# Pre-norm sum of squares moved to the Pool engine, earlier weight splits at layer boundaries, three-bank input transposes, and reordered forget-gate setup

A Trainium2 kernel in raw Bass, reviewed for correctness before it was run.

## The reference

~~~python
import jax, jax.numpy as jnp
from jax import lax
import numpy as np
D_MODEL = 1024
BATCH = 1
SEQ = 512
DEPTH = 2
CHUNK = 64
N_MIXERS = 2
N_HEADS = 16
HEAD_DIM = D_MODEL // N_HEADS
D_FF = 4 * D_MODEL
CONV_WIDTH = 31
Q_BLOCK = 128
RMS_EPS = 1e-6
LN_EPS = 1e-5
MASK_VALUE = -1e30
N_CONV_LAYERS = (DEPTH + 1) // 2
N_ATTN_LAYERS = DEPTH // 2
kernel_name = "hybrid_conformer_conv_fox_sqrelu_sandwich"
def rmsnorm(x, g):
    xf = x.astype(jnp.float32)
    y = xf * lax.rsqrt(jnp.mean(jnp.square(xf), axis=-1, keepdims=True) + RMS_EPS)
    return (y * g.astype(jnp.float32)).astype(x.dtype)
def layernorm(x, g, b):
    xf = x.astype(jnp.float32)
    mu = jnp.mean(xf, axis=-1, keepdims=True)
    var = jnp.mean(jnp.square(xf - mu), axis=-1, keepdims=True)
    y = (xf - mu) * lax.rsqrt(var + LN_EPS)
    return (y * g.astype(jnp.float32) + b.astype(jnp.float32)).astype(x.dtype)
def conformer_conv(h, pw1_w, pw1_b, dw_w, dw_b, ln_g, ln_b, pw2_w, pw2_b):
    a = h @ pw1_w + pw1_b
    u, gate = jnp.split(a, 2, axis=-1)
    u = u * jax.nn.sigmoid(gate)
    y = lax.conv_general_dilated(
        u, dw_w[:, None, :],
        window_strides=(1,),
        padding=((CONV_WIDTH - 1, 0),),
        dimension_numbers=("NWC", "WIO", "NWC"),
        feature_group_count=D_MODEL) + dw_b
    y = layernorm(y, ln_g, ln_b)
    y = jax.nn.silu(y)
    return y @ pw2_w + pw2_b
def forgetting_attention(h, w_in, b_f, w_o):
    B, S, _ = h.shape
    proj = h @ w_in
    q = proj[..., :D_MODEL]
    k = proj[..., D_MODEL:2 * D_MODEL]
    v = proj[..., 2 * D_MODEL:3 * D_MODEL]
    f_logit = proj[..., 3 * D_MODEL:].astype(jnp.float32) + b_f.astype(jnp.float32)
    log_f = jax.nn.log_sigmoid(f_logit)
    F = jnp.cumsum(log_f, axis=1).transpose(0, 2, 1)
    def heads(t):
        return t.reshape(B, S, N_HEADS, HEAD_DIM).transpose(0, 2, 1, 3)
    q, k, v = heads(q), heads(k), heads(v)
    n_blocks = S // Q_BLOCK
    qb = q.reshape(B, N_HEADS, n_blocks, Q_BLOCK, HEAD_DIM).transpose(2, 0, 1, 3, 4)
    Fq = F.reshape(B, N_HEADS, n_blocks, Q_BLOCK).transpose(2, 0, 1, 3)
    kpos = jnp.arange(S)
    scale = HEAD_DIM ** -0.5
    def attend(args):
        q_blk, f_blk, blk = args
        qpos = blk * Q_BLOCK + jnp.arange(Q_BLOCK)
        s = jnp.einsum("bhqd,bhkd->bhqk", q_blk, k,
                       preferred_element_type=jnp.float32) * scale
        s = s + (f_blk[..., None] - F[:, :, None, :])
        s = jnp.where(kpos[None, :] <= qpos[:, None], s, MASK_VALUE)
        p = jax.nn.softmax(s, axis=-1)
        return jnp.einsum("bhqk,bhkd->bhqd", p.astype(v.dtype), v)
    o = lax.map(attend, (qb, Fq, jnp.arange(n_blocks)))
    o = o.transpose(1, 0, 3, 2, 4).reshape(B, S, D_MODEL)
    return o @ w_o
def sqrelu_mlp(h, w_up, w_down):
    return jnp.square(jax.nn.relu(h @ w_up)) @ w_down
def setup_inputs(seed: int = 0) -> dict:
    key = jax.random.key(seed)
    ks = jax.random.split(key, 20)
    f32 = jnp.float32
    D, H = D_MODEL, N_HEADS
    nrm = lambda k, shape, s: jax.random.normal(k, shape, f32) * s
    return {
        "x": jax.random.normal(ks[0], (BATCH, SEQ, D), f32),
        "g_mix_pre": 1.0 + nrm(ks[1], (DEPTH, D), 0.02),
        "g_mix_post": 1.0 + nrm(ks[2], (DEPTH, D), 0.02),
        "g_ffn_pre": 1.0 + nrm(ks[3], (DEPTH, D), 0.02),
        "g_ffn_post": 1.0 + nrm(ks[4], (DEPTH, D), 0.02),
        "conv_pw1_w": nrm(ks[5], (N_CONV_LAYERS, D, 2 * D), D ** -0.5),
        "conv_pw1_b": nrm(ks[6], (N_CONV_LAYERS, 2 * D), 0.02),
        "conv_dw_w": nrm(ks[7], (N_CONV_LAYERS, CONV_WIDTH, D), CONV_WIDTH ** -0.5),
        "conv_dw_b": nrm(ks[8], (N_CONV_LAYERS, D), 0.02),
        "conv_ln_g": 1.0 + nrm(ks[9], (N_CONV_LAYERS, D), 0.02),
        "conv_ln_b": nrm(ks[10], (N_CONV_LAYERS, D), 0.02),
        "conv_pw2_w": nrm(ks[11], (N_CONV_LAYERS, D, D), D ** -0.5),
        "conv_pw2_b": nrm(ks[12], (N_CONV_LAYERS, D), 0.02),
        "attn_w_in": nrm(ks[13], (N_ATTN_LAYERS, D, 3 * D + H), D ** -0.5),
        "attn_b_f": 1.0 + nrm(ks[14], (N_ATTN_LAYERS, H), 0.5),
        "attn_w_o": nrm(ks[15], (N_ATTN_LAYERS, D, D), D ** -0.5),
        "mlp_w_up": nrm(ks[16], (DEPTH, D, D_FF), D ** -0.5),
        "mlp_w_down": nrm(ks[17], (DEPTH, D_FF, D), D_FF ** -0.5),
    }
def reference(x, g_mix_pre, g_mix_post, g_ffn_pre, g_ffn_post,
              conv_pw1_w, conv_pw1_b, conv_dw_w, conv_dw_b, conv_ln_g, conv_ln_b,
              conv_pw2_w, conv_pw2_b, attn_w_in, attn_b_f, attn_w_o,
              mlp_w_up, mlp_w_down):
    for i in range(DEPTH):
        j = i // N_MIXERS
        h = rmsnorm(x, g_mix_pre[i])
        if i % N_MIXERS == 0:
            m = conformer_conv(h, conv_pw1_w[j], conv_pw1_b[j], conv_dw_w[j], conv_dw_b[j],
                               conv_ln_g[j], conv_ln_b[j], conv_pw2_w[j], conv_pw2_b[j])
        else:
            m = forgetting_attention(h, attn_w_in[j], attn_b_f[j], attn_w_o[j])
        x = x + rmsnorm(m, g_mix_post[i])
        h = rmsnorm(x, g_ffn_pre[i])
        x = x + rmsnorm(sqrelu_mlp(h, mlp_w_up[i], mlp_w_down[i]), g_ffn_post[i])
    return x
_drawn_inputs = setup_inputs
def setup_inputs(seed=0):
    import zlib
    import numpy as np
    out = dict(_drawn_inputs(seed))
    spreads = {}
    factors = {'g_mix_post': 2.866,
     'g_ffn_pre': 3.336,
     'g_ffn_post': 10.733,
     'conv_pw1_b': 3.153,
     'conv_ln_g': 2.83,
     'conv_ln_b': 3.283,
     'conv_pw2_b': 4.759}
    for name, (base, spread) in spreads.items():
        noise = np.random.default_rng([zlib.crc32(name.encode()), seed]).standard_normal(out[name].shape)
        drawn = base * np.exp(spread * noise) if base else spread * noise
        out[name] = __import__('jax').numpy.asarray(drawn.astype(out[name].dtype))
    for name, factor in factors.items():
        out[name] = (out[name] * factor).astype(out[name].dtype)
    return out
~~~

## The kernel before

This version passed the check below.

Parts that the change does not touch are left out, as marked.

~~~python
import concourse.bass as bass
from concourse import mybir
F32 = mybir.dt.float32
F32R = mybir.dt.float32r
ALU = mybir.AluOpType
ACT = mybir.ActivationFunctionType
ds = bass.ds
P = 128
D = 1024
S = 512
KB = D // P
TB = S // P
FF = 4 * D
HEADS = 16
HD = D // HEADS
PAIRS = HEADS // 2
W = 31
PADW = S + W + 1
PE_TAPS = 12
DVE_TAPS = W - PE_TAPS
WARM_SQ, WARM_ROOT, WARM_NORM = 4, 5, 13
MASK = 1e30
RMS_EPS = 1e-6
LN_EPS = 1e-5
# ... lines 25 to 27 left out
N_ATT = N_MLP0 + 16
N_WO = N_ATT + PAIRS
N_MLP1 = N_WO + 2
STEPS = N_MLP1 + 16
V_MIX_PRE, V_MIX_POST, V_FFN_PRE, V_FFN_POST = 0, 2, 4, 6
V_PW1B, V_DWB, V_LNG, V_LNB, V_PW2B, V_DW = 8, 10, 11, 12, 13, 14
V_ROWS = V_DW + W
ST_PRE = ("pre0", "pre1", "pre2", "pre3")
ST_POST = ("post0", "post1", "post2", "post3")
ST_VAR = "var"
NTH = {name: n + 1 for n, name in enumerate(
    ["pre0", "var", "post0", "pre1", "post1", "pre2", "post2", "pre3", "post3"])}
RINV_NTH = {name: n + 1 for n, name in enumerate(["pre0", "pre1", "pre2", "pre3"])}
SEQ = [("P", 0), ("P", 1), ("S", 0), ("S", 1), ("V", 0), ("P", 2), ("S", 2), ("S", 3), ("P", 3),
# ... lines 42 to 45 left out
PARTS_OF_P = 12
def build(nc, x, g_mix_pre, g_mix_post, g_ffn_pre, g_ffn_post, conv_pw1_w, conv_pw1_b, conv_dw_w,
# ... lines 48 to 51 left out
    nc.alloc_sbuf_tensor("slab", [P, (nc.sbuf_usable_end - nc.sbuf_base - 256) // 4], F32)
    def put(name, shape, dt, where=None):
        n = 4
        for s in shape[1:]:
# ... lines 56 to 105 left out
    causal = put("causal", [P, S], F32, aa)
    ab, ac = [aa[0]], [aa[0]]
    pThi = put("pThi", [P, TB, S], F32R, aa)
    pTlo = put("pTlo", [P, TB, S], F32R, aa)
    wfhi = put("wfhi", [P, KB, P], F32R, ab)
    wflo = put("wflo", [P, KB, P], F32R, ab)
    Fhi = put("Fhi", [P, S], F32R, aa)
    fwork = put("fwork", [P, 7, S], F32, ac)
    FZ, FB, FABS, FEXP, FLN, FLOG, FCUM = range(7)
    assert aa[0] <= at[0], (aa[0], at[0])
    tmp = put("tmp", [P, 4, S], F32)
    sumsq = put("sumsq", [P, S], F32)
    rinv = put("rinv", [P, S], F32)
    vec = put("vec", [P, KB, V_ROWS], F32)
    ident = put("ident", [P, P], F32)
# ... lines 121 to 132 left out
    psum = nc.alloc_psum_tensor("psum", [P, 8, 512], F32)
    STAT, SCORE, TRP, OUTP = 6, 4, (6, 3), 7
    sem_names = (
        "x_loaded0 x_loaded1 x_loaded2 x_loaded3 vec_loaded wf_loaded raw0 raw1 consts zeroed "
        "vt_done vec_ready xt_done xt_copied "
        "w_hi0 w_hi1 w_ready0 w_ready1 unit0 unit1 "
        "h_hi h_ready p_sq p_sum stat root irms_done spread bcast rinv_done "
        "m_done m_sq m_sum m_zero t1_done x_done "
        "glu_t glu_g glu_s glu_u u_hi u_ready dw_hi dw_lo diag conv_done tap acc y_done y_sum y_zero "
        "mean c_sub c_sq c_sum c_nrm c_silu c_hi c_ready "
        "up_evac up_sq up_hi a_ready dn_evac "
        "wf_zero wf_hi wf_ready f_done f_z f_b f_abs f_exp f_ln f_log f_cum f_hi f_lo f_rows f_base f_ready sel "
        "pr_evac q_hi q_ready k_hi k_ready vtr v_hi v_ready "
        "sc_done sc_seen sc_evac ex_done rc_done p_ready t_done p_hi pt_ready pv_done o_hi o_ready "
        "out_tr out_copied stored"
    ).split()
    s = {n: nc.alloc_semaphore(n) for n in sem_names}
    raw = (s["raw0"], s["raw1"])
# ... lines 151 to 168 left out
    with nc.Block() as block:
        @block.sync
        def _(sp):
# ... lines 172 to 185 left out
            for c in range(4):
                cols = slice(c * 2 * P, (c + 1) * 2 * P)
                sp.dma_start(xin[:, :, cols], xr[:, :, cols]).then_inc(s[f"x_loaded{c}"], 16)
            rows = [(V_MIX_PRE, 2, g_mix_pre), (V_MIX_POST, 2, g_mix_post), (V_FFN_PRE, 2, g_ffn_pre),
                    (V_FFN_POST, 2, g_ffn_post),
# ... lines 191 to 208 left out
            for i in range(2):
                for r in range(2):
                    load(N_PW2 + i, r, by_rows(conv_pw2_w[0], r, (2 * i + r) * 2 * P))
            def mlp_loads(l, n0):
                for half in range(2):
                    with sp.Fori(0, 4) as i:
# ... lines 215 to 238 left out
        def _(pool):
# ... lines 240 to 244 left out
            g.memset(eps[:, 1:2], LN_EPS).then_inc(s["consts"], 1)
            pool.wait_ge(s["consts"], 1)
            g.affine_select(out=ident[:, :], in_=ident[:, :], compare_op=ALU.not_equal, fill=1.0, base=0,
                            pattern=[[-1, P]], channel_multiplier=1).then_inc(s["consts"], 1)
            g.memset(upad[:, :, :], 0.0).then_inc(s["consts"], 1)
            g.memset(onehot[:, :], 0.0).then_inc(s["sel"], 1)
            for q in range(4):
                pool.wait_ge(s["sel"], q + 1)
                g.affine_select(out=onehot[:, :], in_=onehot[:, :], compare_op=ALU.not_equal, fill=1.0,
                                base=-32 * q, pattern=[[-1, HEADS]],
                                channel_multiplier=1).then_inc(s["sel"], 1)
            def y_total(j):
                pool.wait_ge(s["y_done"], j + 1)
                pool.wait_ge(s["y_sum"], j + 1)
                yb = blk(y, j)
                g.tensor_tensor(sumsq[:, :], sumsq[:, :], yb, ALU.add).then_inc(s["y_sum"], 1)
            pool.wait_ge(s["rinv_done"], 1)
            g.memset(sumsq[:, :], 0.0).then_inc(s["y_sum"], 1)
            with pool.Fori(0, KB) as i:
                y_total(i)
            pool.wait_ge(unit[1], 2 * (N_MLP0 + 15) + 4)
            g.memset(wfhi[:, :, :].bitcast(F32), 0.0).then_inc(s["wf_zero"], 1)
            g.memset(wflo[:, :, :].bitcast(F32), 0.0).then_inc(s["wf_zero"], 1)
            pool.wait_ge(s["wf_loaded"], 80)
            pool.wait_ge(s["wf_zero"], 2)
            wsrc = wfraw[:, :, :]
            for q in range(4):
                g.tensor_copy(wfhi[:, :, 32 * q:32 * q + HEADS], wsrc).then_inc(s["wf_hi"], 1)
                pool.wait_ge(s["wf_hi"], q + 1)
                g.tensor_tensor(wflo[:, :, 32 * q:32 * q + HEADS], wsrc,
                                wfhi[:, :, 32 * q:32 * q + HEADS].bitcast(F32),
                                ALU.subtract).then_inc(s["wf_ready"], 1)
            g.memset(kzhi[:, :, :].bitcast(F32), 0.0).then_inc(s["f_base"], 1)
            g.memset(kzlo[:, :, :].bitcast(F32), 0.0).then_inc(s["f_base"], 1)
            g.memset(rhsF[:, :].bitcast(F32), 1.0).then_inc(s["f_base"], 1)
            g.memset(lhsB[:, :], 1.0).then_inc(s["f_base"], 1)
            g.memset(causal[:, :], 0.0).then_inc(s["f_base"], 1)
            pool.wait_ge(s["f_base"], 5)
            g.affine_select(out=causal[:, S - P:S], in_=causal[:, S - P:S], compare_op=ALU.is_ge,
                            fill=MASK, base=0, pattern=[[-1, P]],
                            channel_multiplier=1).then_inc(s["f_base"], 1)
            pool.wait_ge(s["f_rows"], 4)
            def head_rows(h, hh):
                oh = onehot[:, h:h + 1] if isinstance(h, int) else onehot[:, ds(h, 1)]
                g.tensor_tensor(lhsF[:, hh, :], lhsB[:, :], oh.broadcast_to([P, S]),
                                ALU.mult).then_inc(s["f_ready"], 1)
            pool.wait_ge(s["sel"], 5)
            for hh in range(2):
                head_rows(hh, hh)
            with pool.Fori(1, PAIRS) as p:
                for hh in range(2):
                    pool.wait_ge(s["sc_done"], 8 * p + (4 * hh - 4))
                    head_rows(2 * p + hh, hh)
        @block.tensor
        def _(pe):
            pe.sem_inc(unit[0], 2)
            pe.sem_inc(unit[1], 2)
            pe.sem_inc(s["t_done"], 8)
            pe.sem_inc(s["pv_done"], 1)
            def product(bank, u, kb, xhi, xlo, start, stop, cols=None):
                o = psum[:, bank, :]
                pe.matmul(o, whi[:, u, kb, :], xhi, start=start, stop=False)
# ... lines 307 to 310 left out
            def keep_warm(n, bank=OUTP):
                for _ in range(n):
                    pe.matmul(psum[:, bank, 0:P], ones[:, :], ones[:, :], start=True, stop=True)
            def first_step(n, ready, count, v=None):
                for u in range(4):
# ... lines 316 to 319 left out
                        product(u, u, kb, hhi[:, kb, :], hlo[:, kb, :], kb == 0, False)
                pe.wait_ge(ready, count + KB)
                for u in range(4):
                    for kb in (KB - 2, KB - 1):
                        mm = product(u, u, kb, hhi[:, kb, :], hlo[:, kb, :], False, kb == KB - 1)
                    mm.then_inc(unit[u // 2], 1)
                    if v is not None and u == 0:
                        pre_columns(v)
                    if v is not None and u == 2:
                        broadcast(NTH[ST_PRE[v]])
            def whole_unit(n, u, xh=hhi, xl=hlo):
                weights(n, u)
                for kb in range(KB):
                    mm = product(u, u, kb, xh[:, kb, :], xl[:, kb, :], kb == 0, kb == KB - 1)
                mm.then_inc(unit[u // 2], 1)
            def columns(src, first, last):
                for q in range(TB):
                    mm = pe.matmul(psum[:, STAT, q:q + 1], src[:, q * P:(q + 1) * P], ones[:, 0:1],
                                   start=first and q == 0, stop=last, skip_group_check=True)
                return mm
            def broadcast(idx):
                pe.wait_ge(s["spread"], idx)
                pe.matmul(psum[:, STAT, :], ones[:, :], tmp[:, 0, :], start=True,
                          stop=True).then_inc(s["bcast"], 1)
            def pre_columns(v):
                pe.wait_ge(s["p_sum"], KB * (v + 1))
                columns(sumsq, True, True).then_inc(s["stat"], 1)
            def post_stat(b):
                keep_warm(WARM_SQ)
                pe.wait_ge(s["m_sum"], 7 * b + 9)
                columns(sumsq, True, False)
                pe.wait_ge(s["m_sq"], KB * (b + 1))
                columns(tmp[:, 3, :], False, True).then_inc(s["stat"], 1)
                keep_warm(WARM_ROOT)
                broadcast(NTH[ST_POST[b]])
# ... lines 355 to 357 left out
            for k in range(KB):
                t = pe.transpose(psum[:, 7, k * V_ROWS:(k + 1) * V_ROWS], vrows[0:V_ROWS, k * P:(k + 1) * P],
                                 ident[0:V_ROWS, 0:V_ROWS])
            t.then_inc(s["vt_done"], 1)
            for k in range(KB):
                pe.wait_ge(s[f"x_loaded{k // 2}"], 16)
                if k >= 2:
                    pe.wait_ge(s["xt_copied"], k - 1)
                for q in range(TB):
                    t = pe.transpose(psum[:, 4 + k % 2, q * P:(q + 1) * P], xin[:, q, k * P:(k + 1) * P],
                                     ident[:, :])
                t.then_inc(s["xt_done"], 1)
            def conv(j, r):
                pe.wait_ge(s["u_ready"], j + 1)
                pe.wait_ge(s["diag"], j + 1)
                if not (isinstance(j, int) and j < 2):
                    pe.wait_ge(s["y_done"], j - 1)
                o = psum[:, 4 + r, :]
# ... lines 376 to 393 left out
            pe.matmul(psum[:, STAT, :], ones[:, :], sumsq[:, :], start=True,
                      stop=True).then_inc(s["mean"], 1)
            for k in range(KB):
                pe.wait_ge(s["c_sq"], k + 1)
# ... lines 398 to 407 left out
            post_stat(0)
            def mlp(l, n0, v, b):
                for half in range(2):
                    q = 2 * l + half
# ... lines 412 to 440 left out
            for u in range(2):
                weights(N_ATT, u)
            pe.wait_ge(w_ready[1], 2 * N_ATT + 2)
            pe.wait_ge(s["wf_ready"], 4)
            def gate_product(kb):
                o = psum[:, 3, :]
# ... lines 447 to 455 left out
            for kb in (KB - 2, KB - 1):
                mm = gate_product(kb)
            mm.then_inc(s["f_done"], 1)
            pre_columns(2)
            for u in range(3):
# ... lines 461 to 463 left out
                if u == 0:
                    broadcast(NTH[ST_PRE[2]])
            def attention(p, project, fill=None):
                for what, i in SEQ:
                    hh, j = i // 4, i % 4
                    if what == "S":
# ... lines 470 to 472 left out
                        if j == 0:
                            pe.wait_ge(s["f_ready"], 2 * p + (hh + 1))
                        pe.wait_ge(s["sc_evac"], 8 * p + (i + 1))
                        n = P * (j + 1)
# ... lines 477 to 481 left out
                        pe.matmul(o, qlo[:, qb], kzhi[:, hh, 0:n], start=False,
                                  stop=True).then_inc(s["sc_done"], 1)
                    if what == "V":
                        pe.wait_ge(s["pr_evac"], 3 * p + 6)
# ... lines 486 to 534 left out
            for u in range(3):
                product(u, u, KB - 1, ohi[:, KB - 1, :], olo[:, KB - 1, :], False,
                        True).then_inc(unit[u // 2], 1)
            whole_unit(N_WO, 3, ohi, olo)
            for u in range(4):
# ... lines 540 to 552 left out
        def _(act):
            a = nc.scalar
            def split_hi(n, u, single=False):
                r, c = u // 2, u % 2
                act.wait_ge(raw[r], 32 * n + 32)
# ... lines 558 to 562 left out
            def square(src, k, sem_in, count, sem_free, free, sem_out):
                act.wait_ge(sem_in, count)
                if free is not None:
                    act.wait_ge(sem_free, free)
                a.activation(tmp[:, 2 + k % 2, :], src, ACT.Square).then_inc(sem_out, 1)
            def pre_norm(v, row, x_sem, x_count, also=None):
                for k in range(KB):
                    act.wait_ge(x_sem, x_count + k + 1)
                    a.activation(hhi[:, k, :], xT[:, k, :], ACT.Identity,
                                 scale=vcol(row, k)).then_inc(s["h_hi"], 1)
                    square(xT[:, k, :], k, x_sem, x_count + k + 1, s["p_sum"],
                           KB * v + k - 1 if KB * v + k > 1 else None, s["p_sq"])
                    if also:
                        also(k)
            def root(idx, e=0, bank=STAT):
                if idx == ST_VAR:
                    act.wait_ge(s["c_sum"], KB)
                else:
                    act.wait_ge(s["stat"], NTH[idx] - (NTH[idx] > NTH[ST_VAR]))
                a.activation(rms[:, :], psum[:, bank, 0:TB], ACT.Sqrt, scale=1.0 / D,
                             bias=eps[:, e:e + 1]).then_inc(s["root"], 1)
# ... lines 584 to 628 left out
            for k in range(KB):
# ... lines 630 to 635 left out
                a.activation(hhi[:, k, :], tmp[:, k % 2, :], ACT.Copy).then_inc(s["c_hi"], 1)
            def mixer_out(n0, b, dst, bias_row):
                for i in range(2):
                    for u in range(4):
                        k = 4 * i + u
                        done(n0 + i, u)
                        if bias_row is None:
                            e = a.activation(dst[:, k, :], psum[:, u, :], ACT.Copy)
                        else:
# ... lines 645 to 649 left out
                        if k < KB - 1:
                            split_hi(n0 + i + 1, u)
                root(ST_POST[b])
                split_hi(n0 + 2, 3)
            fetch_table(2, ACT.Sqrt)
            mixer_out(N_PW2, 0, m, V_PW2B)
            def mlp(l, n0, b, last):
                v = 1 if l == 0 else 3
                pre_norm(v, V_FFN_PRE + l, s["x_done"], KB * (b - 1))
                root(ST_PRE[v])
                keep_row(ST_PRE[v])
                for half in range(2):
                    q = 2 * l + half
                    def up(i):
                        for u in range(4):
                            act.wait_ge(s["up_sq"], 4 * i + (16 * q + u + 1))
                            a.activation(blk(ahi, 4 * i + u), tmp[:, 2 + u % 2, :],
                                         ACT.Copy).then_inc(s["up_hi"], 1)
                            split_hi(n0 + 8 * half + i + 1, u)
                    with act.Fori(0, 4) as i:
                        up(i)
                    nd = n0 + 8 * half + 4
                    def down(i):
                        for u in range(4):
                            if u >= 2:
                                f = u - 2
                                if half == 0:
                                    done(nd + i, u)
                                    a.activation(blk(m, 2 * i + f), psum[:, 4 + f, :],
                                                 ACT.Copy).then_inc(s["dn_evac"], 1)
                                else:
                                    square(blk(m, 2 * i + f), f, s["m_done"], 2 * i + (KB * b + f + 3),
                                           s["m_sum"], 2 * i + (7 * b + f + 1), s["m_sq"])
                            split_hi(nd + i + 1, u)
                    if half == 0:
                        with act.Fori(0, 4) as i:
                            down(i)
                        continue
# ... lines 688 to 696 left out
                    if not last:
                        split_hi_att(nx, 2)
            def split_hi_att(n, u):
                split_hi(n, u, single=u == 2)
            a.sem_inc(s["dn_evac"], 2)
            mlp(0, N_MLP0, 1, False)
            pre_norm(2, V_MIX_PRE + 1, s["x_done"], KB)
            root(ST_PRE[2])
            fetch_table(3, ACT.Exp)
            keep_row(ST_PRE[2])
            def q_hi(p):
                act.wait_ge(s["pr_evac"], 3 * p + 4)
                if not (isinstance(p, int) and p == 0):
                    act.wait_ge(s["sc_done"], 8 * p)
                a.activation(qhi[:, :], tmp[:, 0, :], ACT.Copy).then_inc(s["q_hi"], 1)
            def k_hi(p):
                act.wait_ge(s["pr_evac"], 3 * p + 5)
                for hh in range(2):
                    rows = slice(HD * hh, HD * hh + HD)
                    a.activation(kzhi[rows, hh, :], tmp[rows, 1, :], ACT.Copy).then_inc(s["k_hi"], 1)
            act.wait_ge(s["f_z"], 1)
            act.wait_ge(s["wf_loaded"], 80)
            a.activation(fwork[:, FABS, :], fwork[:, FZ, :], ACT.Abs, bias=bf[:, 0:1]).then_inc(s["f_abs"], 1)
            act.wait_ge(s["f_abs"], 1)
            a.activation(fwork[:, FEXP, :], fwork[:, FABS, :], ACT.Exp, scale=-1.0).then_inc(s["f_exp"], 1)
            act.wait_ge(s["f_exp"], 1)
            a.activation(fwork[:, FLN, :], fwork[:, FEXP, :], ACT.Ln, bias=1.0).then_inc(s["f_ln"], 1)
            q_hi(0)
            act.wait_ge(s["f_base"], 6)
            k_hi(0)
            act.wait_ge(s["f_cum"], 1)
            a.activation(Fhi[:, :], fwork[:, FCUM, :], ACT.Copy).then_inc(s["f_hi"], 1)
            act.wait_ge(s["f_hi"], 1)
            a.activation(rhsF[0:HEADS, :], Fhi[0:HEADS, :].bitcast(F32), ACT.Copy).then_inc(s["f_rows"], 1)
            a.activation(lhsB[64:64 + HEADS, :], Fhi[64:64 + HEADS, :].bitcast(F32), ACT.Copy,
                         scale=-1.0).then_inc(s["f_rows"], 1)
            fetch_table(4, ACT.Exp)
            for u in range(3):
                split_hi_att(N_ATT + 1, u)
            def attention(p, project, units):
                for what, i in SEQ:
                    hh, j = i // 4, i % 4
                    if what == "S":
                        act.wait_ge(s["sc_evac"], 8 * p + (i + 3))
# ... lines 741 to 781 left out
        def _(dve):
            d = nc.vector
            def split_lo(n, u, single=False):
                r, c = u // 2, u % 2
                dve.wait_ge(w_hi[r], 2 * n + (2 if single else 1 + c))
# ... lines 787 to 791 left out
            def h_lo(v, row, k):
                dve.wait_ge(s["h_hi"], KB * v + k + 1)
                d.scalar_tensor_tensor(hlo[:, k, :], xT[:, k, :], vcol(row, k), hhi[:, k, :].bitcast(F32),
                                       ALU.mult, ALU.subtract).then_inc(s["h_ready"], 1)
            def add_square(k, sem_in, count, sem_out, prev):
                dve.wait_ge(sem_in, count)
                if k == 0:
                    d.tensor_copy(sumsq[:, :], tmp[:, 2 + k % 2, :]).then_inc(sem_out, 1)
                else:
                    dve.wait_ge(sem_out, prev)
                    d.tensor_tensor(sumsq[:, :], sumsq[:, :], tmp[:, 2 + k % 2, :],
                                    ALU.add).then_inc(sem_out, 1)
            def inverse(idx):
                dve.wait_ge(s["root"], NTH[idx])
# ... lines 806 to 816 left out
            d.sem_inc(s["pr_evac"], 3)
            dve.wait_ge(s["vt_done"], 1)
            d.tensor_copy(flat(vec[:, :, :]), psum[:, 7, 0:KB * V_ROWS]).then_inc(s["vec_ready"], 1)
            for k in range(KB + 1):
                if k < KB:
                    dve.wait_ge(s["xt_done"], k + 1)
                    d.tensor_copy(xT[:, k, :], psum[:, 4 + k % 2, :]).then_inc(s["xt_copied"], 1)
                if k >= 1:
                    h_lo(0, V_MIX_PRE, k - 1)
                    add_square(k - 1, s["p_sq"], k, s["p_sum"], k - 1)
                if 1 <= k <= 4:
                    split_lo(0, k - 1)
            dve.wait_ge(s["dw_hi"], 1)
            d.tensor_tensor(dwlo[:, :, :], vec[:, :, V_DW + DVE_TAPS:V_DW + W], dwhi[:, :, :].bitcast(F32),
                            ALU.subtract).then_inc(s["dw_lo"], 1)
            inverse(ST_PRE[0])
            def tap(j, r, t):
# ... lines 834 to 836 left out
                if t == 0:
                    i = d.tensor_scalar(dst, src, vcol(V_DW, j), vcol(V_DWB, j), ALU.mult, ALU.add)
                elif t == 1:
                    i = d.tensor_scalar(dst, src, vcol(V_DW + 1, j), None, ALU.mult)
                else:
                    dve.wait_ge(s["tap"], g - 1)
                    i = d.scalar_tensor_tensor(dst, src, vcol(V_DW + t, j), dst, ALU.mult, ALU.add)
                i.then_inc(s["tap"], 1)
            def conv_block(n, r):
# ... lines 846 to 861 left out
                d.scalar_tensor_tensor(upad[:, r, W - 1:W - 1 + S], tmp[:, 2, :], vcol(V_PW1B, j),
                                       tmp[:, 1, :], ALU.add, ALU.mult).then_inc(s["glu_u"], 1)
                dve.wait_ge(s["glu_u"], j + 1)
                tap(j, r, 0)
# ... lines 866 to 876 left out
                dve.wait_ge(s["tap"], DVE_TAPS * (j + 1))
                d.tensor_tensor(acc1[:, :], acc1[:, :], blk(y, j), ALU.add).then_inc(s["acc"], 1)
                dve.wait_ge(s["acc"], j + 1)
                dve.wait_ge(s["conv_done"], j + 1)
# ... lines 881 to 889 left out
            for k in range(KB):
                d.scalar_tensor_tensor(y[:, k, :], psum[:, STAT, :], -1.0 / D, y[:, k, :], ALU.mult,
                                       ALU.add).then_inc(s["c_sub"], 1)
            inverse(ST_VAR)
            dve.wait_ge(s["bcast"], NTH[ST_VAR])
            for k in range(KB + 1):
# ... lines 896 to 898 left out
                if k >= 1:
                    dve.wait_ge(s["c_hi"], k)
                    d.tensor_tensor(hlo[:, k - 1, :], tmp[:, (k - 1) % 2, :], hhi[:, k - 1, :].bitcast(F32),
                                    ALU.subtract).then_inc(s["c_ready"], 1)
            def mixer_out(n0, b):
                for i in range(2):
                    for u in range(4):
                        k = 4 * i + u
                        if k < KB - 1:
                            add_square(k, s["m_sq"], KB * b + k + 1, s["m_sum"], 7 * b + k + 2)
                            split_lo(n0 + i + 1, u)
            def boundary(b, row_post, v, row_pre):
                inverse(ST_POST[b])
                if b in (0, 2):
                    split_lo(N_MLP0 if b == 0 else N_MLP1, 3)
                dve.wait_ge(s["bcast"], NTH[ST_POST[b]])
                src = mbuf(b)
                for k in range(KB + 1):
                    c = KB * b + k
                    if k < KB:
                        if c >= 2:
                            dve.wait_ge(s["x_done"], c - 1)
                        d.scalar_tensor_tensor(tmp[:, k % 2, :], src[:, k, :], vcol(row_post, k),
                                               psum[:, STAT, :], ALU.mult, ALU.mult).then_inc(s["t1_done"], 1)
                        dve.wait_ge(s["t1_done"], c + 1)
                        d.tensor_tensor(xT[:, k, :], xT[:, k, :], tmp[:, k % 2, :],
                                        ALU.add).then_inc(s["x_done"], 1)
                    if k >= 1 and v is not None:
                        h_lo(v, row_pre, k - 1)
                        add_square(k - 1, s["p_sq"], KB * v + k, s["p_sum"], KB * v + k - 1)
                if v is not None:
                    inverse(ST_PRE[v])
                    dve.wait_ge(s["rinv_done"], RINV_NTH[ST_PRE[v]])
            mixer_out(N_PW2, 0)
            boundary(0, V_MIX_POST, 1, V_FFN_PRE)
            def mlp(l, n0, b, last):
                for half in range(2):
                    q = 2 * l + half
                    def a_lo(i, u):
                        dve.wait_ge(s["up_hi"], 4 * i + (16 * q + u + 1))
                        d.tensor_tensor(blk(alo, 4 * i + u), tmp[:, 2 + u % 2, :],
                                        blk(ahi, 4 * i + u).bitcast(F32),
                                        ALU.subtract).then_inc(s["a_ready"], 1)
                    def up(i, peeled):
                        n = n0 + 8 * half + i
                        for u in range(4):
                            c = 4 * i + (16 * q + u)
                            done(n, u)
                            if not (q == 0 and peeled and u == 0):
                                dve.wait_ge(s["up_sq"], c)
                            d.tensor_tensor(tmp[:, 0, :], psum[:, u, :], rinv[:, :],
                                            ALU.mult).then_inc(s["up_evac"], 1)
                            dve.wait_ge(s["up_evac"], c + 1)
                            if not (q == 0 and peeled and u < 2):
                                dve.wait_ge(s["a_ready"], c - 1)
                            d.scalar_tensor_tensor(tmp[:, 2 + u % 2, :], tmp[:, 0, :], 0.0, tmp[:, 0, :],
                                                   ALU.max, ALU.mult).then_inc(s["up_sq"], 1)
                            if u >= 1:
                                a_lo(i, u - 1)
                            split_lo(n + 1, u)
                        a_lo(i, 3)
                    up(0, True)
                    with dve.Fori(1, 4) as i:
                        up(i, False)
                    nd = n0 + 8 * half + 4
                    if half == 0:
                        with dve.Fori(0, 4) as i:
                            for u in range(4):
                                split_lo(nd + i + 1, u)
                        continue
                    d.memset(sumsq[:, :], 0.0).then_inc(s["m_zero"], 1)
                    dve.wait_ge(s["m_zero"], l + 1)
                    def add_sq(i, f):
                        dve.wait_ge(s["m_sq"], 2 * i + (KB * b + f + 1))
                        dve.wait_ge(s["m_sum"], 2 * i + (7 * b + f + 2))
                        d.tensor_tensor(sumsq[:, :], sumsq[:, :], tmp[:, 2 + f, :],
                                        ALU.add).then_inc(s["m_sum"], 1)
                    def down(i):
                        for u in range(4):
                            if u >= 2:
                                f = u - 2
                                done(nd + i, u)
                                mb = blk(m, 2 * i + f)
                                d.tensor_tensor(mb, psum[:, 4 + f, :], mb, ALU.add).then_inc(s["m_done"], 1)
                            if u == 3:
                                add_sq(i, 0)
# ... lines 985 to 992 left out
                    for f in range(2):
                        done(nd + 3, 2 + f)
                        d.tensor_tensor(m[:, 6 + f, :], psum[:, 4 + f, :], m[:, 6 + f, :],
                                        ALU.add).then_inc(s["m_done"], 1)
                        if f == 0:
                            add_sq(3, 0)
# ... lines 999 to 1013 left out
            def k_evac(p):
                done(N_ATT + p, 1)
                if not (isinstance(p, int) and p == 0):
                    dve.wait_ge(s["k_ready"], 2 * p)
                d.tensor_tensor(tmp[:, 1, :], psum[:, 1, :], rinv[:, :], ALU.mult).then_inc(s["pr_evac"], 1)
            def k_lo(p):
                for hh in range(2):
                    rows = slice(HD * hh, HD * hh + HD)
# ... lines 1022 to 1024 left out
            def v_evac(p):
                dve.wait_ge(unit[1], 2 * (N_ATT + p) + 4)
                if not (isinstance(p, int) and p == 0):
                    dve.wait_ge(s["vtr"], p)
                d.tensor_tensor(tmp[:, 2, :], psum[:, 2, :], rinv[:, :], ALU.mult).then_inc(s["pr_evac"], 1)
            dve.wait_ge(s["f_done"], 1)
            d.tensor_tensor(fwork[:, FZ, :], psum[:, 3, :], rinv[:, :], ALU.mult).then_inc(s["f_z"], 1)
            d.memset(tmp[:, 3, :], 1.0).then_inc(s["f_log"], 1)
            dve.wait_ge(s["f_z"], 1)
            dve.wait_ge(s["wf_loaded"], 80)
            d.tensor_scalar(fwork[:, FB, :], fwork[:, FZ, :], bf[:, 0:1], 0.0, ALU.add,
                            ALU.min).then_inc(s["f_b"], 1)
            q_evac(0)
            k_evac(0)
            v_evac(0)
            dve.wait_ge(s["f_b"], 1)
            dve.wait_ge(s["f_ln"], 1)
            d.tensor_tensor(fwork[:, FLOG, :], fwork[:, FB, :], fwork[:, FLN, :],
                            ALU.subtract).then_inc(s["f_log"], 1)
            dve.wait_ge(s["f_log"], 2)
            d.tensor_tensor_scan(fwork[:, FCUM, :], tmp[:, 3, :], fwork[:, FLOG, :], 0.0,
                                 ALU.mult, ALU.add).then_inc(s["f_cum"], 1)
            q_lo(0)
            k_lo(0)
            dve.wait_ge(s["f_hi"], 1)
            dve.wait_ge(s["f_base"], 6)
            d.tensor_tensor(fwork[:, FZ, :], fwork[:, FCUM, :], Fhi[:, :].bitcast(F32),
                            ALU.subtract).then_inc(s["f_lo"], 1)
            dve.wait_ge(s["f_lo"], 1)
            d.tensor_copy(rhsF[32:32 + HEADS, :], fwork[32:32 + HEADS, FZ, :]).then_inc(s["f_rows"], 1)
            d.tensor_scalar(lhsB[96:96 + HEADS, :], fwork[96:96 + HEADS, FZ, :], -1.0, None,
                            ALU.mult).then_inc(s["f_rows"], 1)
            for u in range(3):
                split_lo(N_ATT + 1, u, single=u == 2)
            def attention(p, project, units):
                def normalise(i):
                    hh, j = i // 4, i % 4
                    dve.wait_ge(s["ex_done"], 8 * p + (i + 1))
                    d.reciprocal(rden[:, i:i + 1], den[:, i:i + 1]).then_inc(s["rc_done"], 1)
                    dve.wait_ge(s["rc_done"], 8 * p + (i + 1))
                    pr = probs(hh, j)
                    d.tensor_scalar(pr, pr, rden[:, i:i + 1], None, ALU.mult).then_inc(s["p_ready"], 1)
                for what, i in SEQ:
                    hh, j = i // 4, i % 4
# ... lines 1069 to 1101 left out
                    if what == "O":
# ... lines 1103 to 1108 left out
                        d.tensor_tensor(dst, psum[rows, OUTP, :], hi.bitcast(F32),
                                        ALU.subtract).then_inc(s["o_ready"], 1)
            with dve.Fori(0, PAIRS - 2) as p:
                attention(p, True, 3)
            attention(PAIRS - 2, True, 4)
            attention(PAIRS - 1, False, 0)
            mixer_out(N_WO, 2)
            boundary(2, V_MIX_POST + 1, 3, V_FFN_PRE + 1)
            mlp(1, N_MLP1, 3, True)
            boundary(3, V_FFN_POST + 1, None, None)
_INS = ["x", "g_mix_pre", "g_mix_post", "g_ffn_pre", "g_ffn_post", "conv_pw1_w", "conv_pw1_b",
        "conv_dw_w", "conv_dw_b", "conv_ln_g", "conv_ln_b", "conv_pw2_w", "conv_pw2_b", "attn_w_in",
        "attn_b_f", "attn_w_o", "mlp_w_up", "mlp_w_down"]
def kernel(**inputs):
    import numpy as np
    import concourse.bacc as bacc
    from concourse import mybir as mb
    from concourse.bass_utils import run_bass_kernel_spmd as run
    nc = bacc.Bacc("TRN2", target_bir_lowering=False, num_devices=1)
    arrays, args = {}, []
    for name in _INS:
        a = np.ascontiguousarray(inputs[name])
        arrays[f"in_{name}"] = a
        args.append(nc.dram_tensor(f"in_{name}", a.shape, mb.dt.from_np(a.dtype),
                                   kind="ExternalInput").ap())
    args.append(nc.dram_tensor("out_x", (1, S, D), F32, kind="ExternalOutput").ap())
# ... lines 1135 to 1138 left out
~~~

## The change

The change shortens the serial stretches around each pre-norm. GpSimd adds the first seven squared blocks, and the TensorEngine folds the eighth in straight from `tmp[:, 3, :]`, so VectorE no longer carries those adds. Weight splits for the second MLP step move into the time when ScalarE and VectorE would wait for the norm statistics, and unit 0 of the second attention step is split earlier, during the forget-gate setup. The input transposes rotate over three PSUM banks, and the ones vector for the forget-gate scan gets its own `fwork` slot, filled early by GpSimd.

~~~diff
--- before.py
+++ after.py
@@ -109,10 +109,10 @@
     pTlo = put("pTlo", [P, TB, S], F32R, aa)
     wfhi = put("wfhi", [P, KB, P], F32R, ab)
     wflo = put("wflo", [P, KB, P], F32R, ab)
     Fhi = put("Fhi", [P, S], F32R, aa)
-    fwork = put("fwork", [P, 7, S], F32, ac)
-    FZ, FB, FABS, FEXP, FLN, FLOG, FCUM = range(7)
+    fwork = put("fwork", [P, 8, S], F32, ac)
+    FZ, FB, FABS, FEXP, FLN, FLOG, FCUM, FONE = range(8)
     assert aa[0] <= at[0], (aa[0], at[0])
     tmp = put("tmp", [P, 4, S], F32)
     sumsq = put("sumsq", [P, S], F32)
     rinv = put("rinv", [P, S], F32)
@@ -140,9 +140,9 @@
         "m_done m_sq m_sum m_zero t1_done x_done "
         "glu_t glu_g glu_s glu_u u_hi u_ready dw_hi dw_lo diag conv_done tap acc y_done y_sum y_zero "
         "mean c_sub c_sq c_sum c_nrm c_silu c_hi c_ready "
         "up_evac up_sq up_hi a_ready dn_evac "
-        "wf_zero wf_hi wf_ready f_done f_z f_b f_abs f_exp f_ln f_log f_cum f_hi f_lo f_rows f_base f_ready sel "
+        "wf_zero wf_hi wf_ready f_done f_z f_b f_abs f_exp f_ln f_log f_cum f_hi f_lo f_one f_rows f_base f_ready sel "
         "pr_evac q_hi q_ready k_hi k_ready vtr v_hi v_ready "
         "sc_done sc_seen sc_evac ex_done rc_done p_ready t_done p_hi pt_ready pv_done o_hi o_ready "
         "out_tr out_copied stored"
     ).split()
@@ -257,12 +257,23 @@
                 pool.wait_ge(s["y_done"], j + 1)
                 pool.wait_ge(s["y_sum"], j + 1)
                 yb = blk(y, j)
                 g.tensor_tensor(sumsq[:, :], sumsq[:, :], yb, ALU.add).then_inc(s["y_sum"], 1)
+            def add_squares(v):
+                for k in range(KB - 1):
+                    pool.wait_ge(s["p_sq"], KB * v + k + 1)
+                    sq = tmp[:, 2 + k % 2, :]
+                    if k == 0:
+                        g.tensor_copy(sumsq[:, :], sq).then_inc(s["p_sum"], 1)
+                    else:
+                        pool.wait_ge(s["p_sum"], 7 * v + k)
+                        g.tensor_tensor(sumsq[:, :], sumsq[:, :], sq, ALU.add).then_inc(s["p_sum"], 1)
+            add_squares(0)
             pool.wait_ge(s["rinv_done"], 1)
             g.memset(sumsq[:, :], 0.0).then_inc(s["y_sum"], 1)
             with pool.Fori(0, KB) as i:
                 y_total(i)
+            add_squares(1)
             pool.wait_ge(unit[1], 2 * (N_MLP0 + 15) + 4)
             g.memset(wfhi[:, :, :].bitcast(F32), 0.0).then_inc(s["wf_zero"], 1)
             g.memset(wflo[:, :, :].bitcast(F32), 0.0).then_inc(s["wf_zero"], 1)
             pool.wait_ge(s["wf_loaded"], 80)
@@ -273,8 +284,9 @@
                 pool.wait_ge(s["wf_hi"], q + 1)
                 g.tensor_tensor(wflo[:, :, 32 * q:32 * q + HEADS], wsrc,
                                 wfhi[:, :, 32 * q:32 * q + HEADS].bitcast(F32),
                                 ALU.subtract).then_inc(s["wf_ready"], 1)
+            g.memset(fwork[:, FONE, :], 1.0).then_inc(s["f_one"], 1)
             g.memset(kzhi[:, :, :].bitcast(F32), 0.0).then_inc(s["f_base"], 1)
             g.memset(kzlo[:, :, :].bitcast(F32), 0.0).then_inc(s["f_base"], 1)
             g.memset(rhsF[:, :].bitcast(F32), 1.0).then_inc(s["f_base"], 1)
             g.memset(lhsB[:, :], 1.0).then_inc(s["f_base"], 1)
@@ -282,8 +294,9 @@
             pool.wait_ge(s["f_base"], 5)
             g.affine_select(out=causal[:, S - P:S], in_=causal[:, S - P:S], compare_op=ALU.is_ge,
                             fill=MASK, base=0, pattern=[[-1, P]],
                             channel_multiplier=1).then_inc(s["f_base"], 1)
+            add_squares(2)
             pool.wait_ge(s["f_rows"], 4)
             def head_rows(h, hh):
                 oh = onehot[:, h:h + 1] if isinstance(h, int) else onehot[:, ds(h, 1)]
                 g.tensor_tensor(lhsF[:, hh, :], lhsB[:, :], oh.broadcast_to([P, S]),
@@ -294,8 +307,9 @@
             with pool.Fori(1, PAIRS) as p:
                 for hh in range(2):
                     pool.wait_ge(s["sc_done"], 8 * p + (4 * hh - 4))
                     head_rows(2 * p + hh, hh)
+            add_squares(3)
         @block.tensor
         def _(pe):
             pe.sem_inc(unit[0], 2)
             pe.sem_inc(unit[1], 2)
@@ -322,9 +336,9 @@
                 for u in range(4):
                     for kb in (KB - 2, KB - 1):
                         mm = product(u, u, kb, hhi[:, kb, :], hlo[:, kb, :], False, kb == KB - 1)
                     mm.then_inc(unit[u // 2], 1)
-                    if v is not None and u == 0:
+                    if v is not None and u == 1:
                         pre_columns(v)
                     if v is not None and u == 2:
                         broadcast(NTH[ST_PRE[v]])
             def whole_unit(n, u, xh=hhi, xl=hlo):
@@ -341,10 +355,12 @@
                 pe.wait_ge(s["spread"], idx)
                 pe.matmul(psum[:, STAT, :], ones[:, :], tmp[:, 0, :], start=True,
                           stop=True).then_inc(s["bcast"], 1)
             def pre_columns(v):
-                pe.wait_ge(s["p_sum"], KB * (v + 1))
-                columns(sumsq, True, True).then_inc(s["stat"], 1)
+                pe.wait_ge(s["p_sum"], 7 * (v + 1))
+                columns(sumsq, True, False)
+                pe.wait_ge(s["p_sq"], KB * (v + 1))
+                columns(tmp[:, 3, :], False, True).then_inc(s["stat"], 1)
             def post_stat(b):
                 keep_warm(WARM_SQ)
                 pe.wait_ge(s["m_sum"], 7 * b + 9)
                 columns(sumsq, True, False)
@@ -360,12 +376,12 @@
                                  ident[0:V_ROWS, 0:V_ROWS])
             t.then_inc(s["vt_done"], 1)
             for k in range(KB):
                 pe.wait_ge(s[f"x_loaded{k // 2}"], 16)
-                if k >= 2:
-                    pe.wait_ge(s["xt_copied"], k - 1)
+                if k >= 3:
+                    pe.wait_ge(s["xt_copied"], k - 2)
                 for q in range(TB):
-                    t = pe.transpose(psum[:, 4 + k % 2, q * P:(q + 1) * P], xin[:, q, k * P:(k + 1) * P],
+                    t = pe.transpose(psum[:, 4 + k % 3, q * P:(q + 1) * P], xin[:, q, k * P:(k + 1) * P],
                                      ident[:, :])
                 t.then_inc(s["xt_done"], 1)
             def conv(j, r):
                 pe.wait_ge(s["u_ready"], j + 1)
@@ -570,9 +586,9 @@
                     act.wait_ge(x_sem, x_count + k + 1)
                     a.activation(hhi[:, k, :], xT[:, k, :], ACT.Identity,
                                  scale=vcol(row, k)).then_inc(s["h_hi"], 1)
                     square(xT[:, k, :], k, x_sem, x_count + k + 1, s["p_sum"],
-                           KB * v + k - 1 if KB * v + k > 1 else None, s["p_sq"])
+                           7 * v + k - 1 if k > 1 else None, s["p_sq"])
                     if also:
                         also(k)
             def root(idx, e=0, bank=STAT):
                 if idx == ST_VAR:
@@ -655,19 +671,27 @@
             mixer_out(N_PW2, 0, m, V_PW2B)
             def mlp(l, n0, b, last):
                 v = 1 if l == 0 else 3
                 pre_norm(v, V_FFN_PRE + l, s["x_done"], KB * (b - 1))
+                split_hi(n0 + 1, 0)
+                split_hi(n0 + 1, 1)
                 root(ST_PRE[v])
+                split_hi(n0 + 1, 2)
                 keep_row(ST_PRE[v])
                 for half in range(2):
                     q = 2 * l + half
-                    def up(i):
+                    def up(i, units=(0, 1, 2, 3)):
                         for u in range(4):
                             act.wait_ge(s["up_sq"], 4 * i + (16 * q + u + 1))
                             a.activation(blk(ahi, 4 * i + u), tmp[:, 2 + u % 2, :],
                                          ACT.Copy).then_inc(s["up_hi"], 1)
-                            split_hi(n0 + 8 * half + i + 1, u)
-                    with act.Fori(0, 4) as i:
+                            if units == (3,) and u == 0:
+                                split_hi(n0 + 1, 3)
+                            elif u in units:
+                                split_hi(n0 + 8 * half + i + 1, u)
+                    if half == 0:
+                        up(0, (3,))
+                    with act.Fori(1 - half, 4) as i:
                         up(i)
                     nd = n0 + 8 * half + 4
                     def down(i):
                         for u in range(4):
@@ -713,8 +737,9 @@
                 act.wait_ge(s["pr_evac"], 3 * p + 5)
                 for hh in range(2):
                     rows = slice(HD * hh, HD * hh + HD)
                     a.activation(kzhi[rows, hh, :], tmp[rows, 1, :], ACT.Copy).then_inc(s["k_hi"], 1)
+            split_hi_att(N_ATT + 1, 0)
             act.wait_ge(s["f_z"], 1)
             act.wait_ge(s["wf_loaded"], 80)
             a.activation(fwork[:, FABS, :], fwork[:, FZ, :], ACT.Abs, bias=bf[:, 0:1]).then_inc(s["f_abs"], 1)
             act.wait_ge(s["f_abs"], 1)
@@ -730,9 +755,9 @@
             a.activation(rhsF[0:HEADS, :], Fhi[0:HEADS, :].bitcast(F32), ACT.Copy).then_inc(s["f_rows"], 1)
             a.activation(lhsB[64:64 + HEADS, :], Fhi[64:64 + HEADS, :].bitcast(F32), ACT.Copy,
                          scale=-1.0).then_inc(s["f_rows"], 1)
             fetch_table(4, ACT.Exp)
-            for u in range(3):
+            for u in (1, 2):
                 split_hi_att(N_ATT + 1, u)
             def attention(p, project, units):
                 for what, i in SEQ:
                     hh, j = i // 4, i % 4
@@ -819,12 +844,11 @@
             d.tensor_copy(flat(vec[:, :, :]), psum[:, 7, 0:KB * V_ROWS]).then_inc(s["vec_ready"], 1)
             for k in range(KB + 1):
                 if k < KB:
                     dve.wait_ge(s["xt_done"], k + 1)
-                    d.tensor_copy(xT[:, k, :], psum[:, 4 + k % 2, :]).then_inc(s["xt_copied"], 1)
+                    d.tensor_copy(xT[:, k, :], psum[:, 4 + k % 3, :]).then_inc(s["xt_copied"], 1)
                 if k >= 1:
                     h_lo(0, V_MIX_PRE, k - 1)
-                    add_square(k - 1, s["p_sq"], k, s["p_sum"], k - 1)
                 if 1 <= k <= 4:
                     split_lo(0, k - 1)
             dve.wait_ge(s["dw_hi"], 1)
             d.tensor_tensor(dwlo[:, :, :], vec[:, :, V_DW + DVE_TAPS:V_DW + W], dwhi[:, :, :].bitcast(F32),
@@ -906,9 +930,9 @@
                         k = 4 * i + u
                         if k < KB - 1:
                             add_square(k, s["m_sq"], KB * b + k + 1, s["m_sum"], 7 * b + k + 2)
                             split_lo(n0 + i + 1, u)
-            def boundary(b, row_post, v, row_pre):
+            def boundary(b, row_post, v, row_pre, n_next=None):
                 inverse(ST_POST[b])
                 if b in (0, 2):
                     split_lo(N_MLP0 if b == 0 else N_MLP1, 3)
                 dve.wait_ge(s["bcast"], NTH[ST_POST[b]])
@@ -924,14 +948,17 @@
                         d.tensor_tensor(xT[:, k, :], xT[:, k, :], tmp[:, k % 2, :],
                                         ALU.add).then_inc(s["x_done"], 1)
                     if k >= 1 and v is not None:
                         h_lo(v, row_pre, k - 1)
-                        add_square(k - 1, s["p_sq"], KB * v + k, s["p_sum"], KB * v + k - 1)
                 if v is not None:
+                    if v != 2:
+                        split_lo(n_next, 0)
                     inverse(ST_PRE[v])
+                    if v != 2:
+                        split_lo(n_next, 1)
                     dve.wait_ge(s["rinv_done"], RINV_NTH[ST_PRE[v]])
             mixer_out(N_PW2, 0)
-            boundary(0, V_MIX_POST, 1, V_FFN_PRE)
+            boundary(0, V_MIX_POST, 1, V_FFN_PRE, N_MLP0 + 1)
             def mlp(l, n0, b, last):
                 for half in range(2):
                     q = 2 * l + half
                     def a_lo(i, u):
@@ -954,9 +981,12 @@
                             d.scalar_tensor_tensor(tmp[:, 2 + u % 2, :], tmp[:, 0, :], 0.0, tmp[:, 0, :],
                                                    ALU.max, ALU.mult).then_inc(s["up_sq"], 1)
                             if u >= 1:
                                 a_lo(i, u - 1)
-                            split_lo(n + 1, u)
+                            if not (half == 0 and peeled):
+                                split_lo(n + 1, u)
+                            elif u < 2:
+                                split_lo(n + 1, u + 2)
                         a_lo(i, 3)
                     up(0, True)
                     with dve.Fori(1, 4) as i:
                         up(i, False)
@@ -1028,34 +1058,35 @@
                     dve.wait_ge(s["vtr"], p)
                 d.tensor_tensor(tmp[:, 2, :], psum[:, 2, :], rinv[:, :], ALU.mult).then_inc(s["pr_evac"], 1)
             dve.wait_ge(s["f_done"], 1)
             d.tensor_tensor(fwork[:, FZ, :], psum[:, 3, :], rinv[:, :], ALU.mult).then_inc(s["f_z"], 1)
-            d.memset(tmp[:, 3, :], 1.0).then_inc(s["f_log"], 1)
             dve.wait_ge(s["f_z"], 1)
             dve.wait_ge(s["wf_loaded"], 80)
             d.tensor_scalar(fwork[:, FB, :], fwork[:, FZ, :], bf[:, 0:1], 0.0, ALU.add,
                             ALU.min).then_inc(s["f_b"], 1)
             q_evac(0)
             k_evac(0)
+            split_lo(N_ATT + 1, 0)
             v_evac(0)
             dve.wait_ge(s["f_b"], 1)
             dve.wait_ge(s["f_ln"], 1)
             d.tensor_tensor(fwork[:, FLOG, :], fwork[:, FB, :], fwork[:, FLN, :],
                             ALU.subtract).then_inc(s["f_log"], 1)
-            dve.wait_ge(s["f_log"], 2)
-            d.tensor_tensor_scan(fwork[:, FCUM, :], tmp[:, 3, :], fwork[:, FLOG, :], 0.0,
+            dve.wait_ge(s["f_log"], 1)
+            dve.wait_ge(s["f_one"], 1)
+            d.tensor_tensor_scan(fwork[:, FCUM, :], fwork[:, FONE, :], fwork[:, FLOG, :], 0.0,
                                  ALU.mult, ALU.add).then_inc(s["f_cum"], 1)
             q_lo(0)
-            k_lo(0)
             dve.wait_ge(s["f_hi"], 1)
             dve.wait_ge(s["f_base"], 6)
             d.tensor_tensor(fwork[:, FZ, :], fwork[:, FCUM, :], Fhi[:, :].bitcast(F32),
                             ALU.subtract).then_inc(s["f_lo"], 1)
             dve.wait_ge(s["f_lo"], 1)
             d.tensor_copy(rhsF[32:32 + HEADS, :], fwork[32:32 + HEADS, FZ, :]).then_inc(s["f_rows"], 1)
             d.tensor_scalar(lhsB[96:96 + HEADS, :], fwork[96:96 + HEADS, FZ, :], -1.0, None,
                             ALU.mult).then_inc(s["f_rows"], 1)
-            for u in range(3):
+            k_lo(0)
+            for u in (1, 2):
                 split_lo(N_ATT + 1, u, single=u == 2)
             def attention(p, project, units):
                 def normalise(i):
                     hh, j = i // 4, i % 4
@@ -1112,9 +1143,9 @@
                 attention(p, True, 3)
             attention(PAIRS - 2, True, 4)
             attention(PAIRS - 1, False, 0)
             mixer_out(N_WO, 2)
-            boundary(2, V_MIX_POST + 1, 3, V_FFN_PRE + 1)
+            boundary(2, V_MIX_POST + 1, 3, V_FFN_PRE + 1, N_MLP1 + 1)
             mlp(1, N_MLP1, 3, True)
             boundary(3, V_FFN_POST + 1, None, None)
 _INS = ["x", "g_mix_pre", "g_mix_post", "g_ffn_pre", "g_ffn_post", "conv_pw1_w", "conv_pw1_b",
         "conv_dw_w", "conv_dw_b", "conv_ln_g", "conv_ln_b", "conv_pw2_w", "conv_pw2_b", "attn_w_in",
~~~

## The check

The check is the build for the chip, then a run in the instruction-level simulator with its race detector on. The run must end, and the outputs must be finite and agree with the reference within bounds. The ways it can end:

A. it passes
B. a data race: two accesses to the same memory (SBUF, PSUM or DRAM) that nothing orders, a PSUM bank conflict among them
C. a semaphore race: a wait that different increments can meet, or an increment or clear that is not ordered with a wait and can change what the wait sees
D. deadlock or hang: instructions wait on each other for ever, whether the build finds the cycle, the simulator stops, or the run times out
E. NaN or inf turns up in an output or on the way
F. wrong values: finite, but they differ from the reference by more than the check allows
G. a read of memory that was never written or still holds another tile's data, or an access out of bounds
H. the build refuses the kernel: no space, an operand or instruction that the hardware rules do not allow, or a check of the builder such as low-precision accumulation
I. the chip stops the program with an error

## The review, before the run

**`p_sum` and `p_sq` counts.** `add_squares(v)` makes seven increments, so `p_sum` stands at 7(v+1) after pass v. Its own chain, `pool.wait_ge(s["p_sum"], 7 * v + k)`, is right for k = 1..6. ScalarE's square k overwrites the slot of square k-2 and waits for `7 * v + k - 1`, which is that consumption. At k = 7 this is 7v+6, which is reachable. The PE waits for 7(v+1), then for `p_sq` at 8(v+1), which matches `tmp[:, 3, :]` holding block 7. VectorE's shown `p_sum` increments are gone, so one engine raises it.

**k = 0, 1 without a free wait.** For v ≥ 1 the earlier readers of `tmp[:, 2:4]` are VectorE's adds and the PE's `post_stat`. ScalarE first waits for `x_done`, which follows `bcast`, `spread`, `root` and `stat`. This is closed.

**`sumsq`.** The Pool copy at k = 0 follows `p_sq`, hence `x_done`, hence the earlier PE columns. The later Pool memset waits for `rinv_done`, which follows the PE read.

**Later writers of `tmp[:, 2]` and `tmp[:, 3]`.** Pool's last read precedes `p_sum`, and the PE's read precedes `stat`. ScalarE takes `root`, and VectorE takes `root` and `rinv_done`, before these slots are used again.

**STAT bank, early start.** `columns(sumsq, True, False)` now starts after only seven blocks. `p_sum` alone does not order it after VectorE's STAT read for block 7 in `boundary`. `pe.wait_ge(ready, count + KB)` in `first_step` does, because `h_lo` of block 7 follows that read. For v = 2, `gate_product` of kb 7 needs the same block first. The two-part accumulation has the same form as `post_stat`.

**Transposes.** Banks are 4, 5, 6. Block k reuses the bank of k-3, and `xt_copied >= k - 2` says that copy ended. Bank 6 is STAT, but `pre_columns(0)` comes after all eight `h_ready`.

**Weight splits.** For n0+1, ScalarE does units 0, 1, `root`, 2, `keep_row`, then 3 inside `up(0, (3,))`. VectorE does 0, `inverse`, 1, then 2 and 3 in the peeled `up`. Each unit is split once on each engine, in the same order per `w_hi` semaphore. The loop then runs `Fori(1, 4)` for half 0 and `Fori(0, 4)` for half 1.

For a cycle: units 0 and 1 need the PE to finish those units of n0, which comes before `pre_columns` at `u == 1`. Unit 2 needs the PE past `pre_columns`, whose inputs are ready by then. `broadcast` needs `spread`, and VectorE's preceding `split_lo(n_next, 0)` needs only ScalarE's unit 0. No cycle. `boundary` with v = 2 skips the splits, so `n_next=None` is never used.

**Attention setup.** `split_hi_att(N_ATT + 1, 0)` follows `keep_row`, so PE unit 0 has already run. VectorE's matching split waits only for it. `k_lo(0)` after `f_rows` has no consumer that holds up `f_hi`. `f_log` has one increment and a wait of 1.

**Pool order.** `add_squares(2)` sits after the gate weights and six `f_base` increments, none of which needs pre-norm 2. `add_squares(3)` follows the last `head_rows`, which waits only for scores.

**`fwork` slot 8.** Eight slots are 16 KiB, exactly `pThi` plus `pTlo` at 8 KiB each, so `FONE` ends where `Fhi` starts. `wfhi`/`wflo` cover only the first 8 KiB. `f_one` orders Pool's write before the scan, and the scan precedes any `pTlo` write through the score chain.

**Least trusted place.** `FONE` is written soon after the last MLP 0 product, earlier than anything wrote that 2 KiB before. If `m` lay there, `boundary` of b = 1 would race with it. The base of `aa` is not shown. The existing early memsets of `wfhi`, `wflo` and `causal` show that neighbouring bytes are free at that moment, and the separate `mbuf` suggests `m` shares space with the attention output. This is a likelihood, not a proof.

**Numerics.** Only the location of the adds and the last fold change, in fp32.

A 86%, B 5%, C 1%, D 4%, E 1%, F 1%, G 1%, H 1%, I 0%.
Forecast: A.

## The result

The version failed with a data race.

~~~text
RaceCondition: Single-core race (core 0)
READ(wraw_54) without proper synchronization with prior op WRITE(wraw_54) that updates raw1 to 272, but this READ only waited on raw1 >= 256. The prior op is SDMA packets on HWDGE queue of SP (qSPDynamicHW) engines 0,1,2,3,4,5,6,7,8,9,10,11,12,13,14,15 (#53 on engine 0).
Prior Instruction I-201 :  SP DMACopy out=[dt.float32@wraw_54_set+2048:[[4096, 128], [256, 4], [1, 256]], R64[SP_bcreg0_lo:SP_bcreg0_hi]] in=[dt.float32@in_mlp_w_up_set:R[SP_tmp_199][[4096, 128], [524288, 4], [1, 256]], R64[SP_bcreg0_lo:SP_bcreg0_hi]] queue=qSPDynamicHW mode=Copy oob_is_err=True cce_op=AluOpType.bypass single_packet=False ant_dge_precooked=True  update:S[raw1]+=16
Current Instruction I-4432 : ACT Activation wait:S[unit1]>=16 out=[dt.float32r@whi_55_set+3072:[[4096, 128], [1, 1024]]] in=[dt.float32@wraw_54_set+2176:[[4096, 128], [256, 8], [1, 128]], 0, 1, 0] func=ActivationFunctionType.Copy  update:S[w_hi1]++1
~~~

## The repair

A later version passed the same check. Against the failing version:

~~~diff
--- before.py
+++ after.py
@@ -673,29 +673,29 @@
                 v = 1 if l == 0 else 3
                 pre_norm(v, V_FFN_PRE + l, s["x_done"], KB * (b - 1))
                 split_hi(n0 + 1, 0)
                 split_hi(n0 + 1, 1)
                 root(ST_PRE[v])
                 split_hi(n0 + 1, 2)
                 keep_row(ST_PRE[v])
                 for half in range(2):
                     q = 2 * l + half
-                    def up(i, units=(0, 1, 2, 3)):
+                    def up(i, first=False):
                         for u in range(4):
                             act.wait_ge(s["up_sq"], 4 * i + (16 * q + u + 1))
                             a.activation(blk(ahi, 4 * i + u), tmp[:, 2 + u % 2, :],
                                          ACT.Copy).then_inc(s["up_hi"], 1)
-                            if units == (3,) and u == 0:
+                            if not first:
+                                split_hi(n0 + 8 * half + i + 1, u)
+                            elif u == 0:
                                 split_hi(n0 + 1, 3)
-                            elif u in units:
-                                split_hi(n0 + 8 * half + i + 1, u)
                     if half == 0:
-                        up(0, (3,))
+                        up(0, True)
                     with act.Fori(1 - half, 4) as i:
                         up(i)
                     nd = n0 + 8 * half + 4
                     def down(i):
                         for u in range(4):
                             if u >= 2:
                                 f = u - 2
                                 if half == 0:
                                     done(nd + i, u)
~~~

## Why

The fault is in ScalarE's new `up`. Its peeled first trip is called as `up(0, (3,))`, and the body decides what to split with these lines:

`if units == (3,) and u == 0:` / `split_hi(n0 + 1, 3)` / `elif u in units:` / `split_hi(n0 + 8 * half + i + 1, u)`

At u = 0 the first branch splits unit 3 of step n0+1. At u = 1 and 2 nothing is split. At u = 3 the first condition is false, but 3 is in `(3,)`, so the second branch runs. With half = 0 and i = 0 it is `split_hi(n0 + 1, 3)` again. Unit 3 of step n0+1 is split twice on ScalarE and once on VectorE.

The message fits the second copy:

- `split_hi` waits for `raw[r]` at 32n+32, and 256 gives n = 7.
- `whi_55_set+3072` is unit 3, since one unit is KB·P = 1024 elements. The read at `wraw_54_set+2176` is raw half 1 (offset 2048) with its second column block.
- The step before the MLP is N_PW2+1, and four pw1 steps (2048 columns at 512 each) plus two pw2 steps put N_MLP0 at 6. So n = 7 is n0+1. The constants' lines are left out, so this is a count from shapes.
- The prior write brings `raw1` to 272 = 256 + 16. That is the first DMA for step 8 into the same raw half, reading `in_mlp_w_up`.

Order of events:

1. ScalarE's u = 0 pass makes the proper split, and `w_hi1` reaches the 2·7+2 = 16 that VectorE needs.
2. VectorE's peeled `up` runs `split_lo(n + 1, u + 2)` at u = 1, which is unit 3. That is the last proper reader of this raw half, so SP may reload it. SP's exact wait is in left-out lines.
3. ScalarE's u = 3 pass waits for `up_sq` at 4. VectorE raises that only after its u = 1 split in program order. The extra split then reads the raw half, and its own waits (`raw1` ≥ 256, `unit1` ≥ 16) have long been met. Nothing orders it against the step-8 DMA.

The same extra split does two more kinds of damage. It rewrites `whi` unit 3 with no wait for the PE's step-7 product, because `unit1` ≥ 16 only says that step 6 is finished. It also leaves `w_hi1` one too high, so VectorE's later waits in that half can pass one split early. `mlp(1, ...)` peels in the same way, so the fault occurs again there. The run stopped before showing either effect.

The repair replaces `units` with a flag. `if not first:` does the ordinary split, and `elif u == 0:` does only `split_hi(n0 + 1, 3)`. At u = 3 of the peeled trip nothing is split. This cures the cause: the surplus read and the surplus increment are gone, and no wait was added to satisfy the checker. The changes to the signature and to `up(0, True)` only carry the flag. The ordinary trips split as before. Nothing else in the change was altered, and the later version passed, so the other areas were not what failed.

The evidence does not settle what values would have come out, nor how far the step-8 DMA had got when the read took place.

## On a chip

Harm is likely on a chip too: the surplus split could copy step-8 weights into `whi` unit 3 while the PE uses it for step 7, with `wlo` still from step 7, and the surplus `w_hi1` count loosens later waits. This rests on the code and on the Trainium skill's architecture overview, which states that engines run independently and that unsynchronised access to shared memory is a real hazard. No chip run is shown, and timing would decide how often the values go wrong.

## The review in hindsight

The wrong step is the claim that ScalarE does unit 3 "inside `up(0, (3,))`" and that "Each unit is split once on each engine". The count was taken from what the argument `(3,)` suggests and not from running the four trips of `for u in range(4)`.

All the lines needed were printed. Evaluating the two conditions at u = 0, 1, 2, 3 gives split, none, none, split, and both splits name unit 3 of n0+1. Totalling `w_hi1` would also have shown it: three splits of units 2 and 3 by ScalarE for step n0+1 against two by VectorE.

The review then went on without recounting and named the placement of `FONE` as its least trusted place, which the repair leaves untouched.

## What to carry to other kernels

When a loop's first trip is peeled and some of its work moved, evaluate every branch for each inner index of the peeled trip, and total the calls per unit on each engine. A special case guarded by a condition on the index, followed by an `elif` on set membership, can fire at two different indices. A surplus consumer whose waits are already met can read a buffer that has been released to the next DMA, and its surplus increment can let later waits on that semaphore pass early.
